# A change to a kernel

A Trainium2 kernel in Tile for eight cores. Each change is traced through the code before it is run; then its result is given, and at the end why.

## The inputs

From the reference program:

~~~python
D_MODEL = 1024
BATCH = 1
SEQ = 2048
DEPTH = 1
CTX_LEN = 256
GRID_W = 64
MIX_WIDTH = D_MODEL
CONV_WIDTH = MIX_WIDTH // 2
RG_WIDTH = MIX_WIDTH - CONV_WIDTH
CONV_K = 31
CONV_PAD = (CONV_K - 1) // 2
RG_CONV_K = 4
RG_PAD_L = RG_CONV_K // 2
RG_PAD_R = RG_CONV_K - 1 - RG_PAD_L
RG_HEADS = 8
RG_HEAD_DIM = RG_WIDTH // RG_HEADS
RG_C = 8.0
FFN_DIM = ((11 * D_MODEL // 4 + 127) // 128) * 128
FFN_CONV_K = 3
N_MOD = 6
LN_EPS = 1e-5
DEEPNORM_ALPHA = (2.0 * DEPTH) ** 0.25
DEEPNORM_BETA = (8.0 * DEPTH) ** -0.25
COL_CONV_GATE = CONV_WIDTH
COL_RG_X = 2 * CONV_WIDTH
COL_RG_GATE = 2 * CONV_WIDTH + RG_WIDTH
IN_COLS = 2 * CONV_WIDTH + 2 * RG_WIDTH
kernel_name = "hybrid_conformer_rglru_dit_trunk"
~~~

The reference program's inputs, by name, type and shape, before any split over the cores:

~~~text
x: bfloat16 [1, 2048, 1024]
c: bfloat16 [1, 1024]
ctx: bfloat16 [1, 256, 1024]
c_ctx: bfloat16 [1024]
w_ada: bfloat16 [1, 1024, 6144]
b_ada: bfloat16 [1, 6144]
w_in: bfloat16 [1, 1024, 2048]
conv_w: bfloat16 [1, 31, 512]
conv_b: bfloat16 [1, 512]
conv_ln_g: bfloat16 [1, 512]
conv_ln_b: bfloat16 [1, 512]
rg_conv_w: bfloat16 [1, 4, 512]
rg_conv_b: bfloat16 [1, 512]
rg_wa: bfloat16 [1, 2, 8, 64, 64]
rg_ba: bfloat16 [1, 2, 512]
rg_wx: bfloat16 [1, 2, 8, 64, 64]
rg_bx: bfloat16 [1, 2, 512]
rg_lambda: bfloat16 [1, 2, 512]
w_out: bfloat16 [1, 1024, 1024]
ln1_g: bfloat16 [1, 1024]
ln1_b: bfloat16 [1, 1024]
ffn_up: bfloat16 [1, 1024, 5632]
ffn_dw: bfloat16 [1, 3, 3, 5632]
ffn_dw_b: bfloat16 [1, 5632]
ffn_down: bfloat16 [1, 2816, 1024]
ln2_g: bfloat16 [1, 1024]
ln2_b: bfloat16 [1, 1024]
~~~

## The kernel

This version passes the check below. Parts that the changes do not touch are left out, as marked.

~~~python
from concourse import bass, mybir
from concourse.masks import make_identity
BF = mybir.dt.bfloat16
F32 = mybir.dt.float32
A = mybir.ActivationFunctionType
O = mybir.AluOpType
E = mybir.EngineType
G = [list(range(8))]
ALPHA = 2.0 ** 0.25
EPS = 1e-5
DBG = None
def input_shard_spec():
# ... lines 13 to 30 left out
def body(tc, nc, ins, out):
# ... lines 32 to 46 left out
    def gather(dst, o, i):
        xchg(dst, [(o, i, "repeat", "R p f -> S p R f", None)])
    pid = nc.sync.partition_id()
    mm = nc.tensor.matmul
# ... lines 51 to 53 left out
    ):
        def bank(i, dt=F32, shape=None):
            return pp.tile(shape or [128, 512], dt, name=f"pb{i}", tag=f"pb{i}")
        def hold(ap):
            nc.vector.memset(ap, 0.0)
        ident = cp.tile([128, 128], BF, name="ident")
# ... lines 60 to 66 left out
        id64 = cp.tile([128, 64], BF, name="id64")
        nc.vector.tensor_tensor(id64[:], ident[:, 0:64], ident[:, 64:128], O.add)
        id32 = cp.tile([128, 32], BF, name="id32")
        nc.vector.tensor_tensor(id32[:], id64[:, 0:32], id64[:, 32:64], O.add)
        WU = cp.tile([128, 8, 704], BF, name="WU")
        DW = cp.tile([128, 6, 9, 32], BF, name="DW")
        DWB = cp.tile([128, 4, 6], F32, name="DWB")
        P3c = cp.tile([128, 32], F32, name="P3c")
        A2 = cp.tile([128, 8, 4], F32, name="A2")
        A2f = A2[:].rearrange("p r b -> p (r b)")
        LT = cp.tile([128, 2, 1024], BF, name="LT")
        LTd = cp.tile([128, 2, 512], BF, name="LTd")
        h2s = cp.tile([128, 2, 8, 128], BF, name="h2s")
        xr1 = cp.tile([128, 2, 1024], BF, name="xr1")
        A2b = cp.tile([128, 32], BF, name="A2b")
        junk = cp.tile([128, 1], F32, name="junk")
        def warm(func):
            nc.scalar.activation(junk[:], eps[:], func)
        with tc.sbuf_pool(name="mix", bufs=1) as mp:
            cin = mp.tile([128, 2, 8], BF, name="cin")
            nc.scalar.dma_start(out=cin[:, 0, :], in_=ins["c"][0, :].rearrange("(p j) -> p j", j=8))
            nc.scalar.dma_start(out=cin[:, 1, :], in_=ins["c_ctx"][:].rearrange("(p j) -> p j", j=8))
            wada_src = ins["w_ada"][0].rearrange("(p j) n -> p j n", j=8)
# ... lines 90 to 92 left out
            nc.sync.dma_start(
                out=PbA[:], in_=ins["b_ada"][:, bass.ds(pid * 256, 256)].rearrange("o (m n) -> (o m) n", m=2)
            )
            x_sb = mp.tile([128, 2, 1024], BF, name="x_sb", tag="x_sb")
            for h in range(2):
                nc.scalar.dma_start(
                    out=x_sb[64 * h : 64 * h + 64, :, :],
                    in_=ins["x"][0, 128 * h : 128 * h + 128, :].rearrange("(q t) d -> t q d", q=2),
# ... lines 101 to 118 stand in the diff
            nc.gpsimd.dma_start(out=P1d[36:37], in_=ins["rg_conv_b"][:].unsqueeze(1).to_broadcast([1, 2, 64]))
            nc.gpsimd.dma_start(out=P1d[37:38], in_=ins["rg_ba"][:])
            nc.gpsimd.dma_start(out=P1d[38:39], in_=ins["rg_bx"][:])
            nc.gpsimd.dma_start(out=P1d[39:40], in_=ins["rg_lambda"][:])
            nc.gpsimd.dma_start(out=P1d[35:36], in_=ins["conv_b"][:].unsqueeze(1).to_broadcast([1, 2, 64]))
            nc.gpsimd.dma_start(out=P1d[0:31], in_=ins["conv_w"][0].unsqueeze(1).to_broadcast([31, 2, 64]))
# ... lines 125 to 129 left out
            nc.gpsimd.memset(XC[:, 256:264], 0.0)
            U = mp.tile([128, 8, 158], BF, name="U")
            nc.gpsimd.memset(U[0:64, 0, 0:15], 0.0)
# ... lines 133 to 144 stand in the diff
                        out=wadaB[:, :, c0 : c0 + 256], in_=wada_src[:, :, bass.ds(2048 + c0 + pid * 512, 256)]
                    )
                nc.sync.dma_start(
# ... lines 148 to 153 stand in the diff
                    nc.sync.dma_start(
                        out=P3[16 + 8 * i : 24 + 8 * i, :].rearrange("r (q c) -> r q c", q=2),
                        in_=ins[nm][0, :].rearrange("(r c) -> r c", c=64).unsqueeze(1).to_broadcast([8, 2, 64]),
                    )
                nc.sync.dma_start(
                    out=P2[:],
                    in_=ins["ffn_dw"][0].rearrange("a b (g c) -> (a b) g c", g=2)[:, :, bass.ds(pid * 352, 352)],
                )
                for g in range(2):
                    b_src = ins["ffn_dw_b"]
                    nc.sync.dma_start(
                        out=PB[3 * g : 3 * g + 2, :],
                        in_=b_src[0, bass.ds(2816 * g + pid * 352, 256)].rearrange("(i c) -> i c", c=128),
                    )
                    nc.sync.dma_start(
                        out=PB[3 * g + 2 : 3 * g + 3, 0:96], in_=b_src[:, bass.ds(2816 * g + 256 + pid * 352, 96)]
                    )
            wo_src = ins["w_out"][0].rearrange("(r p) d -> p r d", p=64)
            WO = {}
            def load_wo(i, t):
                WO[i] = mp.tile([128, 4, 1024], BF, name=f"WO{i}", tag=t)
                hold(WO[i][:, 0, 0:2])
                for q in range(2):
# ... lines 177 to 203 stand in the diff
            nc.vector.tensor_copy(bA[:], ptb[:, 0:2])
            a1p = bank(4)
            for m in range(2):
                for j in range(8):
                    mm(
                        a1p[:, 2 * m : 2 * m + 2],
                        lhsT=wadaA[:, j, 128 * m : 128 * m + 128],
                        rhs=cc16[:, :, j],
                        start=j == 0,
                        stop=j == 7,
                    )
            a1 = mp.tile([128, 4], F32, name="a1")
            for m in range(2):
# ... lines 217 to 248 stand in the diff
                o, i = hT[:, k, :, 0:128], xT[:, k]
                if k % 3 == 2:
                    nc.scalar.activation(o, i, A.Identity, scale=A1f[:, 8 + k, 0:1], bias=A1f[:, k, 0:1])
                else:
                    nc.vector.tensor_scalar(o, i, A1f[:, 8 + k, 0:1], A1f[:, k, 0:1], O.mult, O.add)
            ctm = mp.tile([128, 8, 32], BF, name="ctm")
            nc.gpsimd.tensor_tensor(ctm[:], ctxT[:], A1f[:, 8:16, 1:2].to_broadcast([128, 8, 32]), O.mult)
            for h in range(2):
                nc.gpsimd.tensor_tensor(
                    hT[:, :, h, 128:144],
                    ctm[:, :, 16 * h : 16 * h + 16],
# ... lines 260 to 274 stand in the diff
                pv = ps[:, 0:432].rearrange("p (s c) -> p s c", s=3)
                for s in range(n):
                    w0 = 64 * (s0 + s)
                    for k in range(8):
                        for h in range(2):
                            mm(
                                pv[64 * h : 64 * h + 64, s, :],
                                lhsT=win[2][:, k, w0 : w0 + 64],
# ... lines 283 to 286 left out
                nc.scalar.copy(rx[:, s0 : s0 + n, :], pv[:, 0:n, :])
            pat = "R (h p) S c -> S p R h c"
            with tc.collective(replica_groups=G, shared_outs=[XL[:], XC[:]], sems=1) as cc:
                (r,) = cc.sems
                tot = 0
                for o in range(2):
                    for t, n, c0, cn in ((XC, 256, 128, 16), (XL, 2048, 0, 128)):
                        tot += cc.remote_dma_broadcast_einops(
                            t[64 * o : 64 * o + 64, 2 - o : n + 2 - o].rearrange("p (R h c) -> p R h c", R=8, h=2),
                            rx[:, :, c0 : c0 + cn],
                            remote_sem=r,
                            rearrange=pat,
# ... lines 299 to 307 stand in the diff
                    w0 = 64 * (4 * half + s)
                    for k in range(8):
                        for h in range(2):
                            mm(
                                ps[64 * h : 64 * h + 64, s, :],
                                lhsT=win[w][:, k, w0 : w0 + 64],
                                rhs=hT[:, k, h, 0:128],
                                start=k == 0,
                                stop=k == 7,
# ... lines 317 to 331 stand in the diff
                        for q in range(2):
                            mm(
                                pg[64 * q : 64 * q + 64, s, :],
                                lhsT=win[3][:, k, w0 : w0 + 64],
                                rhs=hT[:, k, :, 64 * q : 64 * q + 64],
                                start=k == 0,
                                stop=k == 7,
                            )
                pgate[half] = pg
            L = 2304
            xr = mp.tile([128, L], BF, name="xr")
            ta = mp.tile([128, L], F32, name="ta")
            av = mp.tile([128, L], F32, name="av")
# ... lines 345 to 354 stand in the diff
                    b = src[:, e - n : e][:, ::-1]
                    mm(pc[0:64, 0:n], lhsT=CW[:, p, :], rhs=f, start=p == 0, stop=p == 1)
                    mm(pc[64:128, 0:n], lhsT=CW[:, p, :], rhs=b, start=p == 0, stop=p == 1)
                sl = slice(c0, c0 + n)
                nc.vector.tensor_scalar(xr[:, sl], pc[:, 0:n], P1c[:, 36:37], None, O.add)
# ... lines 360 to 382 stand in the diff
                nc.vector.tensor_tensor_scan(hs[:, sl], av[:, sl], u1[:, sl], init, O.mult, O.add)
            cps = []
            def conv_taps(k0, k1):
                if not cps:
                    cps.extend([bank(3), bank(4)])
                for k in range(k0, k1):
                    for h in range(2):
                        for q in range(2):
                            mm(
                                cps[h][64 * q : 64 * q + 64, :],
                                lhsT=CD[64 * h : 64 * h + 64, k, :],
                                rhs=U[64 * h : 64 * h + 64, :, 64 * q + k : 64 * q + k + 64],
# ... lines 395 to 470 stand in the diff
                    mm(ph[64 * q : 64 * q + 64, :], lhsT=ident[:, 64:128], rhs=bw[:, b, :, q, :], start=False, stop=True)
# ... lines 472 to 495 stand in the diff
            nc.scalar.activation(m2[:], st[:, 0:128], A.Square)
# ... lines 497 to 559 stand in the diff
                    mm(
                        t1p[q][dh][:],
                        lhsT=ident[:],
                        rhs=ax[:, q, 512 * dh : 512 * dh + 512],
                        start=True,
# ... lines 565 to 587 stand in the diff
            xh = cp.tile([128, 2, 1024], BF, name="xh")
            def stats(q):
                for dh in range(2):
                    nc.vector.bn_stats(bst[:, q, dh, :], t1p[q][dh][:])
                nc.vector.bn_aggr(mv[:, q, :], bst[:, q])
                nc.scalar.activation(sd[:, q, 0:1], mv[:, q, 1:2], A.Sqrt, bias=eps[:])
# ... lines 594 to 622 stand in the diff
            order = (0, 2, 1, 3)
            H2 = {}
            def h2_gather(n):
# ... lines 626 to 628 left out
                xchg(v, [(v, h2s[:, i % 2, :, 64 * (i // 2) : 64 * (i // 2) + 64], "repeat", "R p k t -> S p R k t", None)])
            h2_gather(0)
            z = [fp.tile([128, 34, 66], BF, name=f"z{b}") for b in range(5)]
            zs = fp.tile([128, 18, 66], BF, name="zs")
# ... lines 633 to 635 left out
                nc.gpsimd.memset(t[:, :, 0:1], 0.0)
                nc.gpsimd.memset(t[:, :, 65:66], 0.0)
# ... lines 638 to 643 stand in the diff
            XR = fp.tile([128, 4, 512], BF, name="XR")
            for h in range(2):
# ... lines 646 to 650 left out
            act = [fp.tile([128, 8, 256], BF, name=f"act{b}") for b in range(3)]
            actR = [fp.tile([128, 8, 256], BF, name=f"actR{b}") for b in range(3)]
# ... lines 653 to 671 stand in the diff
            def evac(o, i):
                cnt[0] += 1
                if cnt[0] % 2:
                    nc.scalar.copy(o, i)
                else:
                    nc.vector.tensor_copy(o, i)
            for n, i in enumerate(order):
                for b in range(5):
                    ps = bank((6 * n + b) % 8)
                    for k in range(8):
                        mm(
                            ps[:],
                            lhsT=WU[:, k, 128 * b : 128 * b + 128],
# ... lines 685 to 688 left out
                    evac(z[b][:, 1 + i : 33 : 4, 1:65], ps[:].rearrange("p (R t) -> p R t", R=8))
                ps = bank((6 * n + 5) % 8)
                for k in range(8):
                    for rg in range(2):
                        mm(
# ... lines 694 to 735 left out
            def conv_block(b, b0):
                ps = [bank(b0 + i) for i in range(4)]
# ... lines 738 to 742 left out
            def conv_rest(gate, b0):
                ps = [bank(b0 + i) for i in range(4)]
# ... lines 745 to 768 left out
            for b in range(3):
                pg = conv_block(2 + b, 0) if b < 2 else conv_rest(1, 0)
# ... lines 771 to 777 left out
            def down(i, b, first=False, last=False):
# ... lines 779 to 781 left out
                for r in range(8):
                    for e in range(2):
                        mm(
# ... lines 785 to 789 left out
                            skip_group_check=True,
# ... lines 791 to 825 left out
~~~

## The check

Each version is built for the chip and then run in the instruction-level simulator with its race detector on. The run must end, and the outputs must be finite and agree with the reference within bounds. A version can fail by a data race, a semaphore race, a deadlock, NaN or inf, wrong values, a read of memory that it has not written, or a refusal by the build. The simulator fills memory that was never written with NaN and refuses most reads of bytes that still belong to an earlier tile. Tile gives a tile its slot at its first write; tiles of one tag take their slots in the order in which the code first writes them, while other ready work may be reordered; a deadlock over slots is found when the kernel is built.

## Change 1, to the kernel above

~~~diff
--- before.py
+++ after.py
@@ -101,18 +101,15 @@
                 )
             ctx_sb = mp.tile([32, 1024], BF, name="ctx_sb")
             nc.scalar.dma_start(out=ctx_sb[:], in_=ins["ctx"][0])
+            warm(A.Silu)
             win = [mp.tile([128, 8, 512], BF, name=f"win{i}", tag=f"win{i}") for i in range(4)]
             win_src = ins["w_in"][0].rearrange("(k p) n -> p k n", p=128)
-            def load_win(i):
-                for n in range(2):
-                    c0 = 256 * n
-                    nc.sync.dma_start(
-                        out=win[i][:, :, c0 : c0 + 256], in_=win_src[:, :, 512 * i + c0 : 512 * i + c0 + 256]
-                    )
-            load_win(2)
-            WAc = mp.tile([128, 2, 64], BF, name="WAc")
-            for g, nm in enumerate(["rg_wa", "rg_wx"]):
-                nc.sync.dma_start(out=WAc[:, g, :], in_=ins[nm][0, :, 0].rearrange("d i j -> (d i) j"))
+            def load_win(i, n):
+                c0 = 256 * n
+                nc.sync.dma_start(
+                    out=win[i][:, :, c0 : c0 + 256], in_=win_src[:, :, 512 * i + c0 : 512 * i + c0 + 256]
+                )
+            load_win(2, 0)
             P1 = mp.tile([40, 128], BF, name="P1")
             P1d = P1[:].rearrange("r (q c) -> r q c", q=2)
             nc.gpsimd.dma_start(out=P1d[31:35], in_=ins["rg_conv_w"][0].unsqueeze(1).to_broadcast([4, 2, 64]))
@@ -133,12 +130,14 @@
             nc.gpsimd.memset(U[64:128, 7, 143:158], 0.0)
             WA = mp.tile([128, 2, 128], BF, name="WA")
             nc.vector.memset(WA[:], 0.0)
+            WAc = mp.tile([128, 2, 64], BF, name="WAc")
             wadaB = mp.tile([128, 8, 512], BF, name="wadaB")
             P3 = mp.tile([36, 128], BF, name="P3")
             P2 = mp.tile([9, 2, 352], BF, name="P2")
             PB = mp.tile([6, 128], BF, name="PB")
             nc.gpsimd.memset(PB[:], 0.0)
-            def load_params():
+            def load_wadaB():
+                hold(wadaB[:, 0, 0:512:256])
                 for n in range(2):
                     c0 = 256 * n
                     nc.sync.dma_start(
@@ -148,6 +147,8 @@
                     out=P3[32:36, :],
                     in_=ins["b_ada"][:, bass.ds(2048 + pid * 512, 512)].rearrange("o (m n) -> (o m) n", m=4),
                 )
+            def load_params():
+                hold(P3[0:8, 0:2])
                 for i, nm in enumerate(["ln1_g", "ln1_b"]):
                     nc.sync.dma_start(out=P3[8 * i : 8 * i + 8, :], in_=ins[nm][0, :].rearrange("(k p) -> k p", p=128))
                 for i, nm in enumerate(["conv_ln_g", "conv_ln_b"]):
@@ -177,27 +178,15 @@
                     nc.sync.dma_start(out=WO[i][64 * q : 64 * q + 64], in_=wo_src[:, 4 * i : 4 * i + 4, :])
             up_src = ins["ffn_up"][0].rearrange("(k p) (g n) -> p k g n", p=128, g=2)
             def load_late():
-                hold(WU[:, 0, 0:2])
-                hold(LT[:, 0, 0:2])
-                for i, nm in enumerate(["ln1_g", "ln1_b"]):
-                    nc.sync.dma_start(out=LT[:, i, :], in_=ins[nm][:, :].to_broadcast([128, 1024]))
+                hold(WU[:, 0, 0:704:64])
                 for g in range(2):
                     for c0, n, d0 in ((0, 256, 256 * g), (256, 64, 512 + 64 * g), (320, 32, 640 + 32 * g)):
                         nc.sync.dma_start(out=WU[:, :, d0 : d0 + n], in_=up_src[:, :, g, bass.ds(pid * 352 + c0, n)])
+                hold(LT[:, :, 0])
+                for i, nm in enumerate(["ln1_g", "ln1_b"]):
+                    nc.sync.dma_start(out=LT[:, i, :], in_=ins[nm][:, :].to_broadcast([128, 1024]))
             cc16 = mp.tile([128, 2, 8], BF, name="cc16")
             nc.scalar.activation(cc16[:], cin[:], A.Silu)
-            xT = mp.tile([128, 8, 2, 128], BF, name="xT")
-            ctxT = mp.tile([128, 8, 32], BF, name="ctxT")
-            for q in range(2):
-                tp = bank(q, BF, [128, 8, 128])
-                for k in range(8):
-                    nc.tensor.transpose(tp[:, k, :], x_sb[:, q, 128 * k : 128 * k + 128], ident[:])
-                for h in range(2):
-                    nc.vector.tensor_copy(xT[:, :, h, 64 * q : 64 * q + 64], tp[:, :, 64 * h : 64 * h + 64])
-            tpc = bank(2, BF, [128, 8, 128])
-            for k in range(8):
-                nc.tensor.transpose(tpc[:, k, 0:32], ctx_sb[:, 128 * k : 128 * k + 128], ident[0:32, 0:32])
-            nc.vector.tensor_copy(ctxT[:], tpc[:, :, 0:32])
             ptb = bank(3, BF, [128, 1024])
             nc.tensor.transpose(ptb[:, 0:2], PbA[:], ident[0:2, 0:2])
             bA = mp.tile([128, 2], F32, name="bA")
@@ -217,32 +206,29 @@
                 nc.vector.tensor_scalar(a1[:, 2 * m : 2 * m + 2], a1p[:, 2 * m : 2 * m + 2], bA[:, m : m + 1], None, O.add)
             A1 = mp.tile([128, 8, 4], F32, name="A1")
             gather(A1[:], A1[:], a1[:])
+            hold(win[2][:, 0, 256:258])
+            load_win(2, 1)
+            hold(WAc[:, :, 0])
+            for g, nm in enumerate(["rg_wa", "rg_wx"]):
+                nc.sync.dma_start(out=WAc[:, g, :], in_=ins[nm][0, :, 0].rearrange("d i j -> (d i) j"))
             for i in (1, 0):
                 hold(win[i][:, 0, 0:512:256])
-                load_win(i)
+                for n in range(2):
+                    load_win(i, n)
             A1f = A1[:].rearrange("p r (b c) -> p (r b) c", b=2)
-            pt1 = bank(5, BF, [128, 1024])
-            nc.tensor.transpose(pt1[:, 0:40], P1[:], ident[0:40, 0:40])
-            P1c = mp.tile([128, 40], F32, name="P1c")
-            nc.vector.tensor_copy(P1c[:], pt1[:, 0:40])
-            CW = mp.tile([128, 2, 64], BF, name="CW")
-            for p in range(2):
-                for o in range(2):
-                    sl = slice(64 * o, 64 * o + 64)
-                    c = 31 + 2 * p + o
-                    nc.vector.tensor_scalar(CW[sl, p, :], id64[sl, :], P1c[sl, c : c + 1], None, O.mult)
-            sp = mp.tile([128, 4], F32, name="sp")
-            nc.scalar.activation(sp[:, 0:1], P1c[:, 39:40], A.Softplus, scale=-1.0)
-            nc.vector.tensor_scalar(sp[:, 1:2], sp[:, 0:1], -4.0, None, O.mult)
-            nc.vector.tensor_scalar(sp[:, 2:3], sp[:, 0:1], 4.0, None, O.mult)
-            hb2 = mp.tile([128, 2], F32, name="hb2")
-            nc.vector.tensor_scalar(hb2[:], P1c[:, 37:39], 0.5, None, O.mult)
-            for d in range(2):
-                sl = slice(64 * d, 64 * d + 64)
-                nc.vector.tensor_copy(WA[sl, :, sl], WAc[sl])
-            warm(A.Tanh)
-            ax = mp.tile([128, 2, 1024], BF, name="ax")
-            nc.vector.tensor_scalar(ax[:], x_sb[:], ALPHA, None, O.mult)
+            warm(A.Softplus)
+            xT = mp.tile([128, 8, 2, 128], BF, name="xT")
+            ctxT = mp.tile([128, 8, 32], BF, name="ctxT")
+            for q in range(2):
+                tp = bank(q, BF, [128, 8, 128])
+                for k in range(8):
+                    nc.tensor.transpose(tp[:, k, :], x_sb[:, q, 128 * k : 128 * k + 128], ident[:])
+                for h in range(2):
+                    nc.vector.tensor_copy(xT[:, :, h, 64 * q : 64 * q + 64], tp[:, :, 64 * h : 64 * h + 64])
+            tpc = bank(2, BF, [128, 8, 128])
+            for k in range(8):
+                nc.tensor.transpose(tpc[:, k, 0:32], ctx_sb[:, 128 * k : 128 * k + 128], ident[0:32, 0:32])
+            nc.vector.tensor_copy(ctxT[:], tpc[:, :, 0:32])
             hT = mp.tile([128, 8, 2, 144], BF, name="hT")
             nc.vector.tensor_scalar(A1f[:, 8:16, :], A1f[:, 8:16, :], 1.0, None, O.add)
             for k in range(8):
@@ -260,15 +246,8 @@
                     A1f[:, 0:8, 1:2].to_broadcast([128, 8, 16]),
                     O.add,
                 )
-            CD = mp.tile([128, 31, 64], BF, name="CD")
-            nc.vector.scalar_tensor_tensor(
-                CD[:],
-                id64[:].unsqueeze(1).to_broadcast([128, 31, 64]),
-                0.5,
-                P1c[:, 0:31].unsqueeze(2).to_broadcast([128, 31, 64]),
-                O.mult,
-                O.mult,
-            )
+            for n in range(5):
+                mm(bank(6 + n % 2)[:], lhsT=ident[:], rhs=x_sb[:, 0, 0:512], start=True, stop=True)
             rx = mp.tile([128, 8, 144], BF, name="rx")
             for g, (s0, n) in enumerate(((0, 3), (3, 3), (6, 2))):
                 ps = bank(g)
@@ -299,9 +278,39 @@
                             sizes={"h": 2},
                         )
                 cc.wait_inc(r, tot, acquire=[XL[:], XC[:]])
+            pt1 = bank(5, BF, [128, 1024])
+            nc.tensor.transpose(pt1[:, 0:40], P1[:], ident[0:40, 0:40])
+            P1c = mp.tile([128, 40], F32, name="P1c")
+            nc.vector.tensor_copy(P1c[:], pt1[:, 0:40])
+            CW = mp.tile([128, 2, 64], BF, name="CW")
+            for p in range(2):
+                for o in range(2):
+                    sl = slice(64 * o, 64 * o + 64)
+                    c = 31 + 2 * p + o
+                    nc.vector.tensor_scalar(CW[sl, p, :], id64[sl, :], P1c[sl, c : c + 1], None, O.mult)
+            sp = mp.tile([128, 4], F32, name="sp")
+            nc.scalar.activation(sp[:, 0:1], P1c[:, 39:40], A.Softplus, scale=-1.0)
+            warm(A.Tanh)
+            nc.vector.tensor_scalar(sp[:, 1:2], sp[:, 0:1], -4.0, None, O.mult)
+            nc.vector.tensor_scalar(sp[:, 2:3], sp[:, 0:1], 4.0, None, O.mult)
+            hb2 = mp.tile([128, 2], F32, name="hb2")
+            nc.vector.tensor_scalar(hb2[:], P1c[:, 37:39], 0.5, None, O.mult)
+            for d in range(2):
+                sl = slice(64 * d, 64 * d + 64)
+                nc.vector.tensor_copy(WA[sl, :, sl], WAc[sl])
+            ax = mp.tile([128, 2, 1024], BF, name="ax")
+            nc.vector.tensor_scalar(ax[:], x_sb[:], ALPHA, None, O.mult)
+            CD = mp.tile([128, 31, 64], BF, name="CD")
+            nc.vector.scalar_tensor_tensor(
+                CD[:],
+                id64[:].unsqueeze(1).to_broadcast([128, 31, 64]),
+                0.5,
+                P1c[:, 0:31].unsqueeze(2).to_broadcast([128, 31, 64]),
+                O.mult,
+                O.mult,
+            )
             us = mp.tile([128, 8, 128], BF, name="us")
             tg = mp.tile([128, 8, 128], BF, name="tg")
-            pcg = {}
             def proj_h(w, half, b):
                 ps = bank(b).rearrange("p (s c) -> p s c", s=4)
                 for s in range(4):
@@ -317,15 +326,15 @@
                             )
                 return ps
             def cg(half):
-                pcg[half] = proj_h(1, half, 3)
-                nc.scalar.activation(tg[:, 4 * half : 4 * half + 4, :], pcg[half], A.Tanh, scale=0.5)
+                ps = proj_h(1, half, 3 + half)
+                nc.scalar.activation(tg[:, 4 * half : 4 * half + 4, :], ps, A.Tanh, scale=0.5)
             def cv(half):
-                ps = proj_h(0, half, 4)
+                ps = proj_h(0, half, 5 + half)
                 sl = slice(4 * half, 4 * half + 4)
                 nc.vector.scalar_tensor_tensor(us[:, sl, :], tg[:, sl, :], 1.0, ps, O.add, O.mult)
             pgate = {}
             def gate_mm(half):
-                pg = bank(half).rearrange("p (s c) -> p s c", s=4)
+                pg = bank(5 + half).rearrange("p (s c) -> p s c", s=4)
                 for s in range(4):
                     w0 = 64 * (4 * half + s)
                     for k in range(8):
@@ -345,10 +354,11 @@
             u1 = mp.tile([128, L], BF, name="u1")
             hs = mp.tile([128, L], BF, name="hs")
             chunks = [(0, 256)] + [(256 + 512 * c, 512) for c in range(4)]
+            A2s, TI = {}, {}
             def rg_conv(c):
                 c0, n = chunks[c]
                 src, t0, T = (XC, 0, 256) if c0 == 0 else (XL, c0 - 256, 2048)
-                pc = bank((5, 6, 7, 0, 1)[c])
+                pc = bank((0, 1, 0, 1, 0)[c])
                 for p in range(2):
                     f = src[:, t0 + 2 * p : t0 + 2 * p + n]
                     e = T - t0 + 2 * p
@@ -360,23 +370,26 @@
             def rg_gates(c):
                 c0, n = chunks[c]
                 sl = slice(c0, c0 + n)
-                pa = bank((2, 6, 0, 2, 6)[c])
-                px = bank((5, 7, 1, 5, 7)[c])
+                pa = bank((2, 3, 2, 0, 2)[c])
+                px = bank((7, 4, 7, 1, 7)[c])
                 mm(pa[:, 0:n], lhsT=WA[:, 0, :], rhs=xr[:, sl], start=True, stop=True)
                 mm(px[:, 0:n], lhsT=WA[:, 1, :], rhs=xr[:, sl], start=True, stop=True)
                 nc.scalar.activation(ta[:, sl], pa[:, 0:n], A.Tanh, scale=0.5, bias=hb2[:, 0:1])
+                ti = TI[c] = mp.tile([128, 512], BF, name="ti", bufs=3)
+                nc.scalar.activation(ti[:, 0:n], px[:, 0:n], A.Tanh, scale=0.5, bias=hb2[:, 1:2])
                 nc.scalar.activation(av[:, sl], ta[:, sl], A.Exp, scale=sp[:, 1:2], bias=sp[:, 1:2])
-                a2 = mp.tile([128, 512], F32, name="a2", bufs=2)
+                a2 = A2s[c] = mp.tile([128, 512], F32, name="a2", bufs=2)
                 nc.gpsimd.tensor_tensor(a2[:, 0:n], av[:, sl], av[:, sl], O.mult)
-                ti = mp.tile([128, 512], BF, name="ti", bufs=2)
-                nc.scalar.activation(ti[:, 0:n], px[:, 0:n], A.Tanh, scale=0.5, bias=hb2[:, 1:2])
                 nc.scalar.activation(ta[:, sl], ta[:, sl], A.Tanh, scale=sp[:, 2:3], bias=sp[:, 2:3])
-                nc.vector.scalar_tensor_tensor(u1[:, sl], ti[:, 0:n], 1.0, xr[:, sl], O.add, O.mult)
-                nc.vector.scalar_tensor_tensor(ta[:, sl], a2[:, 0:n], 1.0, ta[:, sl], O.add, O.mult)
+            def rg_u(c):
+                c0, n = chunks[c]
+                sl = slice(c0, c0 + n)
+                nc.vector.scalar_tensor_tensor(u1[:, sl], TI[c][:, 0:n], 1.0, xr[:, sl], O.add, O.mult)
+                nc.vector.scalar_tensor_tensor(ta[:, sl], A2s[c][:, 0:n], 1.0, ta[:, sl], O.add, O.mult)
             def rg_scan(c):
                 c0, n = chunks[c]
                 sl = slice(c0, c0 + n)
-                sq = mp.tile([128, 512], BF, name="sq", bufs=2)
+                sq = mp.tile([128, 512], BF, name="sq", bufs=5)
                 nc.scalar.activation(sq[:, 0:n], ta[:, sl], A.Sqrt, scale=0.25)
                 nc.vector.tensor_tensor(u1[:, sl], u1[:, sl], sq[:, 0:n], O.mult)
                 init = 0.0 if c0 == 0 else hs[:, c0 - 1 : c0]
@@ -395,76 +408,129 @@
                                 start=k == 0,
                                 stop=k == 30,
                             )
+            pd = {}
+            def ada2():
+                pb = pd["A"] = bank(5, BF, [128, 1024])
+                nc.tensor.transpose(pb[:, 0:36], P3[:], ident[0:36, 0:36])
+                a2p = bank(6)
+                for m in range(4):
+                    for j in range(8):
+                        mm(
+                            a2p[:, m : m + 1],
+                            lhsT=wadaB[:, j, 128 * m : 128 * m + 128],
+                            rhs=cc16[:, 0:1, j],
+                            start=j == 0,
+                            stop=j == 7,
+                        )
+                nc.vector.tensor_copy(P3c[:], pb[:, 0:32])
+                P3b = mp.tile([128, 4], F32, name="P3b")
+                nc.vector.tensor_copy(P3b[:], pb[:, 32:36])
+                a2c = mp.tile([128, 4], F32, name="a2c")
+                nc.vector.tensor_tensor(a2c[:], a2p[:, 0:4], P3b[:], O.add)
+                gather(A2[:], A2[:], a2c[:])
+            G1r = mp.tile([128, 1024], BF, name="G1r")
+            G2r = cp.tile([128, 1024], BF, name="G2r")
+            def bcast_row(o, c0, b):
+                for e in range(2):
+                    pg = bank(b)
+                    for k in range(4):
+                        c = c0 + 4 * e + k
+                        mm(
+                            pg[:, 128 * k : 128 * k + 128],
+                            lhsT=A2b[:, c : c + 1].to_broadcast([128, 128]),
+                            rhs=ident[:],
+                            start=True,
+                            stop=True,
+                        )
+                    nc.scalar.copy(o[:, 512 * e : 512 * e + 512], pg[:])
+            def fold(e, i, j):
+                e.tensor_tensor(WO[i][:, j], WO[i][:, j], G1r[:], O.mult)
+            DWc = cp.tile([128, 6, 10], F32, name="DWc")
+            DWn = mp.tile([128, 6], F32, name="DWn")
+            def dw_params():
+                P2x = mp.tile([9, 2, 128], BF, name="P2x")
+                nc.vector.tensor_copy(P2x[:, 0, :].rearrange("p (g c) -> p g c", g=2), P2[:, :, 256:320])
+                for o in range(2):
+                    nc.vector.tensor_copy(
+                        P2x[:, 1, 64 * o : 64 * o + 64].rearrange("p (g c) -> p g c", g=2), P2[:, :, 320:352]
+                    )
+                pb = bank(7, BF, [128, 1024])
+                blocks = [P2[:, 0, 0:128], P2[:, 0, 128:256], P2[:, 1, 0:128], P2[:, 1, 128:256], P2x[:, 0, :], P2x[:, 1, :]]
+                for b in range(6):
+                    nc.tensor.transpose(pb[:, 10 * b : 10 * b + 9], blocks[b], ident[0:9, 0:9])
+                nc.tensor.transpose(pb[:, 64:70], PB[:], ident[0:6, 0:6])
+                nc.vector.tensor_copy(DWc[:, :, 0:9], pb[:, 0:60].rearrange("p (b r) -> p b r", r=10)[:, :, 0:9])
+                nc.vector.tensor_copy(DWn[:], pb[:, 64:70])
             cg(0)
-            for c in range(5):
-                rg_conv(c)
-                if c == 0:
-                    hold(win[3][:, 0, 0:512:256])
-                    load_win(3)
-                    hold(wadaB[:, 0, 0:512:256])
-                    load_params()
+            cg(1)
+            rg_conv(0)
+            load_wadaB()
+            for n in range(2):
+                hold(win[3][:, 0, 256 * n : 256 * n + 2])
+                load_win(3, n)
+            load_params()
+            rg_conv(1)
             cv(0)
             rg_gates(0)
-            cg(1)
-            rg_gates(1)
             cv(1)
             a2a(U[:], U[:, :, 15:143], us[:])
+            rg_gates(1)
+            rg_conv(2)
+            rg_u(0)
+            rg_conv(3)
+            ada2()
             rg_gates(2)
+            rg_u(1)
+            rg_conv(4)
+            gate_mm(0)
+            rg_u(2)
             nc.vector.tensor_copy(U[64:128, :, 0:15], U[0:64, :, 128:143])
             nc.vector.tensor_copy(U[0:64, :, 143:158], U[64:128, :, 15:30])
             nc.vector.tensor_copy(U[0:64, 1:8, 0:15], U[64:128, 0:7, 128:143])
             nc.vector.tensor_copy(U[64:128, 0:7, 143:158], U[0:64, 1:8, 15:30])
-            load_wo(0, "win2")
-            load_wo(1, "win1")
-            load_wo(2, "win0")
-            conv_taps(0, 5)
+            load_wo(2, "win2")
+            load_wo(3, "win1")
+            load_wo(0, "win0")
             rg_gates(3)
-            conv_taps(5, 15)
+            nc.vector.tensor_copy(A2b[:], A2f)
+            conv_taps(0, 4)
             rg_gates(4)
-            conv_taps(15, 31)
+            bcast_row(G1r[:], 0, 6)
+            conv_taps(4, 12)
+            gate_mm(1)
+            load_wo(1, "win3")
+            conv_taps(12, 20)
+            dw_params()
+            conv_taps(20, 31)
+            rg_u(3)
+            for j in range(4):
+                fold(nc.vector, 2, j)
+            rg_u(4)
+            for j in range(2):
+                fold(nc.gpsimd, 3, j)
             warm(A.Sqrt)
             for c in range(5):
                 rg_scan(c)
             yv = mp.tile([128, 8, 2, 64], BF, name="yv")
-            for h in range(2):
-                nc.scalar.activation(
-                    yv[:, :, h, :], cps[h][:].rearrange("p (s t) -> p s t", s=8), A.Identity, bias=P1c[:, 35:36]
-                )
+            nc.scalar.activation(
+                yv[:, :, 0, :], cps[0][:].rearrange("p (s t) -> p s t", s=8), A.Identity, bias=P1c[:, 35:36]
+            )
+            nc.vector.tensor_scalar(
+                yv[:, :, 1, :], cps[1][:].rearrange("p (s t) -> p s t", s=8), P1c[:, 35:36], None, O.add
+            )
             YC = mp.tile([128, 8, 128], BF, name="YC")
             a2a(YC[:], YC[:], yv[:].rearrange("p s h t -> p s (h t)"))
-            gate_mm(0)
-            gate_mm(1)
-            load_wo(3, "win3")
-            pd = bank(2, BF, [128, 1024])
-            pt3 = pd[:, 128:164]
-            nc.tensor.transpose(pt3, P3[:], ident[0:36, 0:36])
-            P3b = mp.tile([128, 4], F32, name="P3b")
-            a2p = bank(5)
-            for m in range(4):
-                for j in range(8):
-                    mm(
-                        a2p[:, m : m + 1],
-                        lhsT=wadaB[:, j, 128 * m : 128 * m + 128],
-                        rhs=cc16[:, 0:1, j],
-                        start=j == 0,
-                        stop=j == 7,
-                    )
-            P2x = mp.tile([9, 2, 128], BF, name="P2x")
-            nc.gpsimd.tensor_copy(P2x[:, 0, :].rearrange("p (g c) -> p g c", g=2), P2[:, :, 256:320])
-            for o in range(2):
-                nc.gpsimd.tensor_copy(
-                    P2x[:, 1, 64 * o : 64 * o + 64].rearrange("p (g c) -> p g c", g=2), P2[:, :, 320:352]
-                )
-            blocks = [P2[:, 0, 0:128], P2[:, 0, 128:256], P2[:, 1, 0:128], P2[:, 1, 128:256], P2x[:, 0, :], P2x[:, 1, :]]
-            for b in range(6):
-                nc.tensor.transpose(pd[:, 10 * b : 10 * b + 9], blocks[b], ident[0:9, 0:9])
-            nc.tensor.transpose(pd[:, 64:70], PB[:], ident[0:6, 0:6])
+            warm(A.Gelu_apprx_tanh)
+            gate = mp.tile([128, 8, 128], BF, name="gate")
+            for half in range(2):
+                sl = slice(4 * half, 4 * half + 4)
+                nc.scalar.activation(gate[:, sl, :], pgate[half], A.Gelu_apprx_tanh)
             ysq = mp.tile([128, 8, 128], BF, name="ysq")
             hsum = mp.tile([128, 8, 128], BF, name="hsum")
             fw = hs[:, 256:L].rearrange("p (b sh q t) -> p b sh q t", b=2, sh=8, q=2)
             bw = hs[:, 256:L][:, ::-1].rearrange("p (b sh q t) -> p b sh q t", b=2, sh=8, q=2)
             for b in range(2):
-                ph = bank(6 + b)
+                ph = bank(b)
                 for q in range(2):
                     mm(ph[64 * q : 64 * q + 64, :], lhsT=ident[:, 0:64], rhs=fw[:, b, :, q, :], start=True, stop=False)
                 for q in range(2):
@@ -472,24 +538,18 @@
                 nc.scalar.copy(hsum[:, 4 * b : 4 * b + 4, :], ph[:].rearrange("p (s c) -> p s c", s=4))
             YH = mp.tile([128, 8, 128], BF, name="YH")
             a2a(YH[:], YH[:], hsum[:])
-            nc.vector.tensor_copy(P3c[:], pt3[:, 0:32])
-            nc.vector.tensor_copy(P3b[:], pt3[:, 32:36])
-            a2c = mp.tile([128, 4], F32, name="a2c")
-            nc.vector.tensor_tensor(a2c[:], a2p[:, 0:4], P3b[:], O.add)
-            gather(A2[:], A2[:], a2c[:])
-            DWc = mp.tile([128, 6, 10], F32, name="DWc")
-            nc.vector.tensor_copy(DWc[:, :, 0:9], pd[:, 0:60].rearrange("p (b r) -> p b r", r=10)[:, :, 0:9])
-            DWn = mp.tile([128, 6], F32, name="DWn")
-            nc.vector.tensor_copy(DWn[:], pd[:, 64:70])
-            for sg in range(4):
-                for i in range(4):
-                    p = 32 * ((i + sg) % 4)
-                    nc.gpsimd.tensor_copy(DWB[p : p + 32, sg, :], DWn[32 * i : 32 * i + 32, :])
+            warm(A.Sqrt)
+            for j in range(2, 4):
+                fold(nc.vector, 3, j)
+            for j in range(4):
+                fold(nc.vector, 0, j)
+            for j in range(4):
+                fold(nc.gpsimd, 1, j)
             nc.vector.tensor_tensor(ysq[:], YC[:], YC[:], O.mult)
-            st = bank(3)
+            st = bank(2)
             for r in range(8):
                 mm(st[:, 0:128], lhsT=ones_bd[:], rhs=YC[:, r, :], start=r == 0, stop=r == 7)
-            st2 = bank(4)
+            st2 = bank(7)
             for r in range(8):
                 mm(st2[:, 0:128], lhsT=ones_bd[:], rhs=ysq[:, r, :], start=r == 0, stop=r == 7)
             m2 = mp.tile([128, 128], F32, name="m2")
@@ -497,63 +557,28 @@
             var = mp.tile([128, 128], F32, name="var")
             nc.vector.scalar_tensor_tensor(var[:], m2[:], -1.0, st2[:, 0:128], O.mult, O.add)
             nc.scalar.activation(var[:], var[:], A.Sqrt, bias=eps[:])
-            rs = mp.tile([128, 128], F32, name="rs")
-            nc.vector.reciprocal(rs[:], var[:])
+            warm(A.Silu)
             rsb = mp.tile([128, 128], BF, name="rsb")
-            nc.vector.tensor_copy(rsb[:], rs[:])
+            nc.vector.reciprocal(rsb[:], var[:])
             nm = mp.tile([128, 128], BF, name="nm")
-            nc.vector.scalar_tensor_tensor(nm[:], st[:, 0:128], -1.0, rs[:], O.mult, O.mult)
+            nc.vector.scalar_tensor_tensor(nm[:], st[:, 0:128], -1.0, rsb[:], O.mult, O.mult)
             yn = mp.tile([128, 8, 128], BF, name="yn")
-            nc.vector.tensor_tensor(yn[:], YC[:], rsb[:].unsqueeze(1).to_broadcast([128, 8, 128]), O.mult)
-            nc.vector.tensor_tensor(yn[:], yn[:], nm[:].unsqueeze(1).to_broadcast([128, 8, 128]), O.add)
             ycv = mp.tile([128, 8, 128], BF, name="ycv")
-            warm(A.Silu)
+            for r0 in range(0, 8, 2):
+                sl = slice(r0, r0 + 2)
+                nc.vector.tensor_tensor(yn[:, sl], YC[:, sl], rsb[:].unsqueeze(1).to_broadcast([128, 2, 128]), O.mult)
+                nc.vector.tensor_tensor(yn[:, sl], yn[:, sl], nm[:].unsqueeze(1).to_broadcast([128, 2, 128]), O.add)
             for r in range(8):
                 nc.scalar.activation(
                     ycv[:, r, :], yn[:, r, :], A.Silu, scale=P3c[:, 16 + r : 17 + r], bias=P3c[:, 24 + r : 25 + r]
                 )
-            gate = mp.tile([128, 8, 128], BF, name="gate")
+            warm(A.Sqrt)
             yrg = mp.tile([128, 8, 128], BF, name="yrg")
             for half in range(2):
                 sl = slice(4 * half, 4 * half + 4)
-                nc.scalar.activation(gate[:, sl, :], pgate[half], A.Gelu_apprx_tanh)
                 nc.vector.tensor_tensor(yrg[:, sl], YH[:, sl], gate[:, sl], O.mult)
             dbg("ycv", ycv[:])
             dbg("yrg", yrg[:])
-            warm(A.Sqrt)
-            hg = cp.tile([128, 8], F32, name="hg")
-            hb = cp.tile([128, 8], F32, name="hb")
-            nc.vector.scalar_tensor_tensor(hg[:], A2f[:, 16:24], 1.0, P3c[:, 0:8], O.add, O.mult)
-            nc.vector.scalar_tensor_tensor(hb[:], A2f[:, 16:24], 1.0, P3c[:, 8:16], O.add, O.mult)
-            nc.vector.tensor_tensor(hb[:], hb[:], A2f[:, 8:16], O.add)
-            for b in range(6):
-                nc.gpsimd.tensor_tensor(
-                    DW[:, b],
-                    id32[:].unsqueeze(1).to_broadcast([128, 9, 32]),
-                    DWc[:, b, 0:9].unsqueeze(2).to_broadcast([128, 9, 32]),
-                    O.mult,
-                )
-            nc.gpsimd.tensor_copy(A2b[:], A2f)
-            load_late()
-            nc.vector.tensor_scalar(LT[:, 0:2, :], LT[:, 0:2, :], ALPHA, None, O.mult)
-            mps = [[bank(2), bank(5)], [bank(6), bank(7)]]
-            def w_out(grp, kh):
-                y = ycv if grp == 0 else yrg
-                for k in range(4):
-                    d0 = 128 * (4 * kh + k)
-                    for r in range(8):
-                        for q in range(2):
-                            mm(
-                                mps[q][kh][:, 128 * k : 128 * k + 128],
-                                lhsT=WO[2 * grp + r // 4][64 * q : 64 * q + 64, r % 4, d0 : d0 + 128],
-                                rhs=y[64 * q : 64 * q + 64, r, :],
-                                start=(grp == 0 and r == 0 and k == 0),
-                                stop=(grp == 1 and r == 7),
-                                skip_group_check=True,
-                            )
-            w_out(0, 0)
-            w_out(0, 1)
-            mixT = mp.tile([128, 2, 8, 128], BF, name="mixT")
             t1p = [[bank(0), bank(1)], [bank(3), bank(4)]]
             for q in range(2):
                 for dh in range(2):
@@ -565,23 +590,32 @@
                         stop=False,
                         skip_group_check=True,
                     )
-            for kh in range(2):
-                w_out(1, kh)
-                for k in range(4):
-                    kk = 4 * kh + k
-                    sl = slice(128 * k, 128 * k + 128)
-                    nc.vector.tensor_scalar(mixT[:, 0, kk, :], mps[0][kh][:, sl], A2f[:, kk : kk + 1], None, O.mult)
-                    nc.scalar.activation(mixT[:, 1, kk, :], mps[1][kh][:, sl], A.Copy, scale=A2f[:, kk : kk + 1])
-            for q in range(2):
-                for kk in range(8):
-                    mm(
-                        t1p[q][kk // 4][:, 128 * (kk % 4) : 128 * (kk % 4) + 128],
-                        lhsT=mixT[:, q, kk, :],
-                        rhs=ident[:],
-                        start=False,
-                        stop=kk % 4 == 3,
-                        skip_group_check=True,
-                    )
+            def w_out(r, last=False):
+                y = yrg if r >= 8 else ycv
+                for dh in range(2):
+                    for q in range(2):
+                        mm(
+                            t1p[q][dh][:],
+                            lhsT=y[64 * q : 64 * q + 64, r % 8, :],
+                            rhs=WO[r // 4][64 * q : 64 * q + 64, r % 4, 512 * dh : 512 * dh + 512],
+                            start=False,
+                            stop=last,
+                            skip_group_check=True,
+                        )
+            for r in range(8, 16):
+                w_out(r)
+            hg = cp.tile([128, 8], F32, name="hg")
+            hb = cp.tile([128, 8], F32, name="hb")
+            nc.vector.scalar_tensor_tensor(hg[:], A2f[:, 16:24], 1.0, P3c[:, 0:8], O.add, O.mult)
+            nc.vector.scalar_tensor_tensor(hb[:], A2f[:, 16:24], 1.0, P3c[:, 8:16], O.add, O.mult)
+            nc.vector.tensor_tensor(hb[:], hb[:], A2f[:, 8:16], O.add)
+            load_late()
+            for sg in range(4):
+                for i in range(4):
+                    p = 32 * ((i + sg) % 4)
+                    nc.gpsimd.tensor_copy(DWB[p : p + 32, sg, :], DWn[32 * i : 32 * i + 32, :])
+            for r in range(8):
+                w_out(r, r == 7)
             bst = cp.tile([128, 2, 2, 6], F32, name="bst")
             mv = cp.tile([128, 2, 2], F32, name="mv")
             sd = cp.tile([128, 2, 3], F32, name="sd")
@@ -594,29 +628,26 @@
             def inv(q):
                 nc.vector.reciprocal(sd[:, q, 1:2], sd[:, q, 0:1])
                 nc.vector.scalar_tensor_tensor(sd[:, q, 2:3], mv[:, q, 0:1], -1.0, sd[:, q, 1:2], O.mult, O.mult)
+            def norm(q):
+                nc.scalar.activation(xh[:, q, 512:1024], t1p[q][1][:], A.Identity, scale=sd[:, q, 1:2], bias=sd[:, q, 2:3])
+                nc.vector.tensor_scalar(xh[:, q, 0:512], t1p[q][0][:], sd[:, q, 1:2], sd[:, q, 2:3], O.mult, O.add)
             def h2_out(q):
-                tp = bank((2, 5)[q], BF, [128, 8, 128])
+                tp = [bank((2, 6)[q] + d, BF, [128, 4, 128]) for d in ((0, 3) if q == 0 else (0, 1))]
                 for k in range(8):
-                    nc.tensor.transpose(tp[:, k, :], xh[:, q, 128 * k : 128 * k + 128], ident[:])
+                    nc.tensor.transpose(tp[k // 4][:, k % 4, :], xh[:, q, 128 * k : 128 * k + 128], ident[:])
                 for k in range(8):
-                    o, i = h2s[:, q, k, :], tp[:, k, :]
-                    if k % 2:
+                    o, i = h2s[:, q, k, :], tp[k // 4][:, k % 4, :]
+                    if k >= 4:
                         nc.scalar.activation(o, i, A.Identity, scale=hg[:, k : k + 1], bias=hb[:, k : k + 1])
                     else:
                         nc.vector.tensor_scalar(o, i, hg[:, k : k + 1], hb[:, k : k + 1], O.mult, O.add)
             stats(0)
             inv(0)
-            for dh in range(2):
-                nc.scalar.activation(
-                    xh[:, 0, 512 * dh : 512 * dh + 512], t1p[0][dh][:], A.Identity, scale=sd[:, 0, 1:2], bias=sd[:, 0, 2:3]
-                )
+            norm(0)
             stats(1)
+            h2_out(0)
             inv(1)
-            h2_out(0)
-            for dh in range(2):
-                nc.vector.tensor_scalar(
-                    xh[:, 1, 512 * dh : 512 * dh + 512], t1p[1][dh][:], sd[:, 1, 1:2], sd[:, 1, 2:3], O.mult, O.add
-                )
+            norm(1)
             h2_out(1)
         with tc.sbuf_pool(name="ffn", bufs=1) as fp:
             HH = [fp.tile([128, 8, 512], BF, name="H2", tag="H2", bufs=4) for _ in range(4)]
@@ -638,6 +669,14 @@
             nc.gpsimd.memset(zs[:], 0.0)
             for n in range(1, 4):
                 h2_gather(n)
+            for b in range(6):
+                nc.gpsimd.tensor_tensor(
+                    DW[:, b],
+                    id32[:].unsqueeze(1).to_broadcast([128, 9, 32]),
+                    DWc[:, b, 0:9].unsqueeze(2).to_broadcast([128, 9, 32]),
+                    O.mult,
+                )
+            nc.vector.tensor_scalar(LT[:], LT[:], ALPHA, None, O.mult)
             for q in range(2):
                 nc.gpsimd.tensor_tensor(xr1[:, q], xh[:, q], LT[:, 0, :], O.mult)
                 nc.gpsimd.tensor_tensor(xr1[:, q], xr1[:, q], LT[:, 1, :], O.add)
@@ -653,19 +692,7 @@
             WD = fp.tile([128, 3, 8, 1024], BF, name="WD")
             zero = fp.tile([128, 32], BF, name="zero")
             nc.gpsimd.memset(zero[:], 0.0)
-            G2r = fp.tile([128, 1024], BF, name="G2r")
-            for e in range(2):
-                pg = bank(6 + e)
-                for k in range(4):
-                    c = 24 + 4 * e + k
-                    mm(
-                        pg[:, 128 * k : 128 * k + 128],
-                        lhsT=A2b[:, c : c + 1].to_broadcast([128, 128]),
-                        rhs=ident[:],
-                        start=True,
-                        stop=True,
-                    )
-                nc.vector.tensor_copy(G2r[:, 512 * e : 512 * e + 512], pg[:])
+            bcast_row(G2r[:], 24, 7)
             for n in range(8):
                 mm(bank(3 + n % 2)[:], lhsT=ident[:], rhs=xh[:, 0, 0:512], start=True, stop=True)
             cnt = [0]
~~~

### Trace

1. Hunks in order, without judgement.
 - Front: `warm(A.Silu)`; `load_win(i, n)` loads one half; WAc DMAs move later; `load_wadaB` splits from `load_params`; `load_late` reorders WU and LT.
 - Transposes of x and ctx move after the A1 gather; five dummy matmuls go to banks 6 and 7.
 - P1c, CW, sp, WA, ax and CD move after the XL/XC collective.
 - New banks for cg, cv, gate_mm, rg_conv, rg_gates; `rg_u` is split out; ti has 3 buffers, sq 5.
 - `ada2`, `bcast_row`, `fold` and `dw_params` are new; WO tags are permuted; gate activation moves earlier.
 - LN in bf16 `rsb`; w_out accumulates directly into t1p; mps and mixT are gone.
 - `norm` and `h2_out` split by bank; DW and LT scaling move into the ffn scope; G2r and DWc move to cp.

2. Front loads. Are all win[2] columns written? `load_win(2, 0)` covers 0:256. After the gather, `hold(win[2][:, 0, 256:258])` and `load_win(2, 1)` cover 256:512. For win 1 and 0, `for n in range(2): load_win(i, n)` covers both halves, and win[3] gets a hold and load per n. WAc is held at column 0, then fully loaded, ahead of its copies into WA. P3 rows 32:36 come from `load_wadaB`; rows 0:32 from `load_params`, with a hold only on rows 0:8. Both are called before `ada2` transposes `P3[:]`. Nothing there is left unwritten.

3. WU: `hold(WU[:, 0, 0:704:64])` touches 0, 64, ..., 640. The block at 672:704 holds no held element, so its DMA may go early. WU has no earlier printed user, and the six DMAs cover 0:256, 512:576, 640:672, 256:512, 576:640, 672:704, which is all 704. Only timing changes.

4. PSUM slots, one per tag as the names indicate. Uses in written order:
 - bank 0: tp, rx, conv0, conv2, conv4, pa3, ph0, t1p[0][0].
 - bank 1: tp, rx, conv1, conv3, px3, ph1, t1p[0][1].
 - bank 2: tpc, rx, pa0, pa2, pa4, st, h2_out.
 - bank 3: ptb, cg0, pa1, cps[0], t1p[1][0]. Bank 4: a1p, cg1, px1, cps[1], t1p[1][1].
 - bank 5: pt1, cv0, ada2's pb, pgate[0], h2_out. Bank 6: dummies, cv1, a2p, G1r twice, pgate[1], h2_out.
 - bank 7: dummies, px0, px2, px4, dw_params, st2, h2_out, G2r.
 
 Could a holder need its successor? pgate[0] occupies bank 5 until its Gelu; the next bank 5 user is `h2_out(0)`, much later. pgate[1] follows the second `bcast_row` half, whose reader is a `scalar.copy` written before it. pa3 follows conv4, which is evacuated by a vector add into xr before it. cps lasts until yv, and t1p[1] is written after yv. Every release depends only on earlier code, so no cycle.

5. WO slots. `load_wo(2, "win2")` follows the last win[2] read (rx). `load_wo(3, "win1")` follows cg(1). `load_wo(0, "win0")` follows cv(1). `load_wo(1, "win3")` follows `gate_mm(1)`, the last win[3] reader. Does that last hold block Vector while the PE needs Vector? Before gate_mm(1) the PE needs U's edge copies, xr chunk 4 and `A2b`, all Vector instructions written earlier. Closed.

6. ti and a2. Order: gates0, gates1, u0, gates2, u1, u2, gates3, gates4, u3, u4. a2 has two slots: gates2 reuses a2[0], released by u0, which precedes it; gates3 and gates4 come after u1 and u2. ti with three never holds more than two or three. All five `rg_u` precede the five `rg_scan`, so u1 and ta hold the finished products when Sqrt and the multiply read them. Inside `rg_gates`, `ta` is read by Exp before the second Tanh overwrites it; `rg_u` then makes (a2+1)·ta as before.

7. Modulation path. Is A2 complete before use? `ada2` writes a2c and calls `gather(A2[:], ...)`; `nc.vector.tensor_copy(A2b[:], A2f)` follows. The collective order changes from U, YC, YH, A2 to U, A2, YC, YH, alike on all cores. The body of xchg is left out, so its semaphores cannot be traced; A2, U, YC are distinct tiles.

8. Does the fold equal the old scaling? `bcast_row` has lhsT `A2b[:, c]` broadcast and rhs ident, so row m, column n is A2b[n, c]. For e=0, k=0 c=0; e=1, k=0 c=4; e=1, k=3 c=7. G1r[:, 128c+n] is thus the gate of output feature 128c+n. The removed code scaled mixT chunk kk by `A2f[:, kk : kk + 1]`, the same factor on the same feature. Folds: WO[2] j 0..3 on Vector; WO[3] 0,1 on GpSimd and 2,3 on Vector; WO[0] 0..3; WO[1] 0..3. Each slice once. GpSimd operands are SBUF only, as its rule requires.

9. w_out. lhsT is `y[64q:64q+64, r % 8, :]` (64×128), rhs 64×512, output [128, 512] fp32, one bank. For r=8: yrg[0], WO[2] slice 0; r=15: yrg[7], WO[3] slice 3; r=0: ycv[0], WO[0]; r=7: ycv[7], WO[1] slice 3, with stop. This matches the old `WO[2 * grp + r // 4]`. q selects a token half, as mps[q] did. Flags: only the ax matmul has `start=True`, over the whole bank and all four quadrants; the rest add. The Trainium skill's page on PSUM warns that two row tiles must not write one bank together. Here q=0 (rows 0–63) writes banks 0 and 1, q=1 (rows 64–127) writes banks 3 and 4; the ax matmul uses all rows and so overlaps either tile. No collision.

10. Two readers on one bank? `norm` gives Scalar t1p[q][1] and Vector t1p[q][0]; `h2_out` splits by k//4, so Vector reads bank 2 or 6 and Scalar 5 or 7. yv splits by cps. st is read by Scalar (m2) and Vector (nm), a tracked same-tile pair, which the dependency tracking serialises.

11. dw_params: 9-column transposes start at 10b. The skill's PSUM page says an odd count zeroes the following half-word: that is column 10b+9, which `[:, :, 0:9]` never reads. DWc is now in cp, so reading it in the ffn scope is valid. DWn stays in mp and is read by the DWB copies inside that scope. LT is scaled before xr1 reads it.

12. Operand rules and accuracy. `nm` takes one PSUM input and one SBUF input, as Vector allows. `reciprocal` into bf16 is not an accumulation. yn and nm use the same rounded rsb, so the mean cancels consistently. Folded weights add one bf16 rounding, while the bf16 mixT rounding disappears; the error is comparable.

13. Space: in mix, removed mixT 4096 B and rs 512 B; added G1r 2048, ti 1024, sq 3072; in cp, G2r 2048 and DWc 240. Growth is about 3 KiB; a rough total of the printed mix and cp tiles is near 185 KiB against 208 KiB.

14. Weighing: no printed line gives a race, cycle, unwritten read or illegal operand. The riskiest new access is w_out accumulating straight into t1p with WO folded in place; it is closed by the start=True ax matmul written ahead and by the distinct banks per q. Residual doubt lies in the unseen xchg and in numeric tolerance. The forecast is a pass.

Verdict before the run: it passes the check (chance of passing: 82 in 100).

### Result

The version was refused by the build.

~~~text
ValueError: Not accumulating in float32! This might be a precision bug. Fix or silence `with nc.allow_low_precision(reason=...):`
~~~

## Trying a fix

The message names no line: it refuses an instruction whose result is not float32. The change adds one likely candidate, `nc.vector.reciprocal(rsb[:], var[:])`, where `rsb` is a BF tile and `var` is F32. The version before wrote the reciprocal into `rs`, an F32 tile, and rounded it with `tensor_copy`. The change removed `rs` and set this off. Step 12 passed the line because a reciprocal is no accumulation, but the guard likely goes by the output's dtype. The other printed reciprocal writes `sd`, which is F32, and the new matmul sums go to F32 banks. The repair can supply a float32 output and a separate rounding. `var` has no later reader, so it can take the reciprocal in place without a new tile. `nm` and `yn` keep using the same `rsb`.

~~~diff
--- before.py
+++ after.py
@@ -560,5 +560,6 @@
             warm(A.Silu)
             rsb = mp.tile([128, 128], BF, name="rsb")
-            nc.vector.reciprocal(rsb[:], var[:])
+            nc.vector.reciprocal(var[:], var[:])
+            nc.vector.tensor_copy(rsb[:], var[:])
             nm = mp.tile([128, 128], BF, name="nm")
             nc.vector.scalar_tensor_tensor(nm[:], st[:, 0:128], -1.0, rsb[:], O.mult, O.mult)
~~~

The reciprocal now has float32 input and output, and a plain copy makes the bf16 value, a form the kernel used before. Both run on Vector over tiles whose order is tracked, and no space is added. The build stopped early, so a later fault may still be hidden: slots in the new bank order, the left-out collective code, or the tolerance of the folded weights. These weigh more than the patch itself. Chance of passing: 70 in 100.

The patched version passed the check.

The run confirms that the bf16 output of `reciprocal` was what the build refused and that no second fault was hidden, though the patched version was not run on a chip. The patch meets the guard: the reciprocal is written in float32 and then rounded by a copy. It gains no precision that a reader uses, since Vector computes in float32 internally and `nm` and `yn` still read the bf16 `rsb`; in that sense it only quiets the check. It gives up one Vector instruction that the change had saved. Restoring the F32 tile `rs`, also for `nm`, is another place to mend.

## Why change 1 failed

The deciding rule comes from the message: unless low precision is explicitly allowed, the build refuses an instruction that its guard covers when the result is not float32. That `reciprocal` is covered, although it sums nothing, is borne out by the runs, since the patch changed only that call's destination and moved the rounding into a copy. Before the change, the F32 tile `rs` between the two steps protected these lines.

On a chip. The build refuses this version, so no program exists and nothing reaches a chip.

The trace in hindsight. Step 12 went wrong. It met the very line and closed it with "`reciprocal` into bf16 is not an accumulation." That describes the arithmetic, but it assumed without checking that the builder's guard follows the ordinary meaning of its name. Step 14 carried the error on: it found no illegal operand in the printed lines and left its doubt to `xchg` and the tolerance, while the refused line was printed. Step 12 also counts one added bf16 rounding where there are two: the gate, which the old code took from `A2f` in `F32`, is first rounded into the bf16 `A2b`, and the product with `WO` is then rounded again.

The printed code gave a warning. The removed lines paid for a separate `tensor_copy` to reach bf16, and the other printed reciprocal, in `inv`, writes `sd`, also `F32`. So no printed passing line showed a bf16 `reciprocal`, while bf16 outputs of `tensor_scalar`, `scalar_tensor_tensor` and even `tensor_tensor_scan` into `hs` did stand in passing code. The new pairing of operation and dtype deserved to stay open.

Step 13 is slightly off: `DWc` moves from `mp` to `cp`, so its 240 bytes are no growth while both pools are open. The listed items give 8192 added less 4608 removed, 3584 bytes.

To carry over. When a change drops a float32 intermediate and lets `nc.vector.reciprocal` write a bf16 tile directly, expect the build to refuse it unless low precision is explicitly allowed: here the builder's float32 guard covered that call although it accumulates nothing, and a float32 result with a separate copy to bf16 passed.
